# A change to a kernel

A Trainium2 kernel in raw Bass. Each change is traced through the code before it is run; then its result is given, and at the end why.

## The inputs

From the reference program:

~~~python
D_MODEL = 1024
BATCH = 1
SEQ = 256
DEPTH = 2
GRID_W = 64
CTX_LEN = 256
N_MOD = 6
NORM_EPS = 1e-6
ROPE_BASE = 10000.0
Q_BLOCK = 128
MLA_HEADS = 8
MLA_HEAD_DIM = D_MODEL // 16
MLA_ROPE_DIM = D_MODEL // 32
MLA_Q_RANK = 3 * D_MODEL // 8
MLA_KV_RANK = D_MODEL // 4
MLA_W = MLA_HEADS * MLA_HEAD_DIM
DIFF_HEADS = 4
DIFF_HEAD_DIM = D_MODEL // 16
DIFF_W = DIFF_HEADS * 2 * DIFF_HEAD_DIM
MIX_W = MLA_W + DIFF_W
IN_SIZES = (MLA_Q_RANK, MLA_KV_RANK, MLA_ROPE_DIM, DIFF_W, DIFF_W, DIFF_W)
IN_SPLITS = (384, 640, 672, 1184, 1696)
PROJ_W = 2208
PEER_HEADS = 8
PEER_TOPK = 16
N_KEYS = 128
N_EXPERTS = N_KEYS * N_KEYS
PEER_KEY_DIM = D_MODEL // 4
PEER_KEY_HALF = PEER_KEY_DIM // 2
PEER_CHUNK = 128
kernel_name = 'hybrid_mla_diffattn_peer_dit'
_drawn_inputs = setup_inputs
def setup_inputs(seed: int = 0) -> dict:
    key = jax.random.key(seed)
    ks = jax.random.split(key, 23)
    nrm = jax.random.normal
    f32 = jnp.float32
    L, D = DEPTH, D_MODEL
    def w(k, shape, fan_in):
        return nrm(k, shape, f32) * (fan_in ** -0.5)
    def gain(k, shape):
        return 1.0 + 0.02 * nrm(k, shape, f32)
    return dict(
        x=nrm(ks[0], (BATCH, SEQ, D), f32),
        c=nrm(ks[1], (BATCH, D), f32),
        ctx=nrm(ks[2], (BATCH, CTX_LEN, D), f32),
        c_ctx=nrm(ks[3], (D,), f32),
        norm_attn_g=gain(ks[4], (L, D)),
        norm_ffn_g=gain(ks[5], (L, D)),
        w_ada=0.5 * w(ks[6], (L, D, N_MOD * D), D),
        b_ada=0.01 * nrm(ks[7], (L, N_MOD * D), f32),
        w_in=w(ks[8], (L, D, PROJ_W), D),
        mla_q_norm_g=gain(ks[9], (L, MLA_Q_RANK)),
        mla_wq_up=w(ks[10], (L, MLA_Q_RANK, MLA_HEADS * MLA_HEAD_DIM), MLA_Q_RANK),
        mla_wq_rope=w(ks[11], (L, MLA_Q_RANK, MLA_HEADS * MLA_ROPE_DIM), MLA_Q_RANK),
        mla_kv_norm_g=gain(ks[12], (L, MLA_KV_RANK)),
        mla_wk_up=w(ks[13], (L, MLA_KV_RANK, MLA_W), MLA_KV_RANK),
        mla_wv_up=w(ks[14], (L, MLA_KV_RANK, MLA_W), MLA_KV_RANK),
        diff_lambda=0.1 * nrm(ks[15], (L, 4, DIFF_HEAD_DIM), f32),
        diff_subnorm_g=gain(ks[16], (L, 2 * DIFF_HEAD_DIM)),
        w_out=w(ks[17], (L, MIX_W, D), MIX_W),
        peer_wq=w(ks[18], (L, D, PEER_HEADS * PEER_KEY_DIM), D),
        peer_subkeys=w(ks[19], (L, 2, N_KEYS, PEER_KEY_HALF), PEER_KEY_HALF),
        peer_u=w(ks[20], (L, N_EXPERTS, D), D),
        peer_v=0.5 * nrm(ks[21], (L, N_EXPERTS, D), f32),
        final_norm_g=gain(ks[22], (D,)),
    )
def setup_inputs(seed=0):
    import zlib
    import numpy as np
    out = dict(_drawn_inputs(seed))
    spreads = {}
    factors = {'norm_attn_g': 6.419,
     'norm_ffn_g': 3.151,
     'b_ada': 2.713,
     'mla_q_norm_g': 8.0,
     'mla_wq_rope': 2.784,
     'mla_kv_norm_g': 8.0,
     'diff_lambda': 6.64,
     'diff_subnorm_g': 5.899,
     'final_norm_g': 2.818}
    for name, (base, spread) in spreads.items():
        noise = np.random.default_rng([zlib.crc32(name.encode()), seed]).standard_normal(out[name].shape)
        drawn = base * np.exp(spread * noise) if base else spread * noise
        out[name] = __import__('jax').numpy.asarray(drawn.astype(out[name].dtype))
    for name, factor in factors.items():
        out[name] = (out[name] * factor).astype(out[name].dtype)
    return out
~~~

## The kernel

This version passes the check below. Parts that the changes do not touch are left out, as marked.

~~~python
import math
from contextlib import ExitStack
import concourse.bass as bass
# ... lines 4 to 9 stand in the diff
P = 128
D = 1024
KD = D // P
DEPTH = 2
# ... lines 14 to 19 left out
PH, TOPK, NK = 8, 16, 128
SLOTS = PH * TOPK
W = 512
NA = 3
NB = 3
WSLOTS = 5
KP = 2
HP, HW = 4, 256
GROUP = 32
# ... lines 29 to 32 left out
RING = 8
# ... lines 34 to 37 left out
AHEAD = 16
BOTH = (0, 1)
THREE = (0, 1, 2)
CTX, LAT = 0, 1
# ... lines 42 to 45 left out
LOWEST = -3.0e38
# ... lines 47 to 55 left out
def front(l, g, ts, keys=True, queries=True):
    out = []
    for some in (ts[:2], ts[2:]):
        out += [("stat", l, g, t, 1) for t in some] + [("norm", l, g, t, 1) for t in some]
    names = (["qd"] if queries else []) + (["kd", "vd"] if keys else []) + (["cq"] if queries else []) + (["kv"] if keys else [])
    prior = None
    for n in names:
        if (prior, n) == ("qd", "cq"):
            out.append(("turn", l, g, prior, ts))
            prior = None
        out += [("in", l, g, n, ts, part) for part in range(PARTS)]
        if prior and prior != "vd":
            out.append(("turn", l, g, prior, ts))
        if n in ("cq", "kv"):
            out.append(("root", l, g, n, ts))
        prior = n
    out.append(("turn", l, g, prior, ts))
    if queries:
        out += [("up", l, g, "q", ts), ("up", l, g, "r", ts)]
    if keys:
        out.append(("up", l, g, "k", ts))
    if queries:
        out.append(("turn", l, g, "q", ts))
    if keys:
        out += [("up", l, g, "v", ts), ("turn", l, g, "k", ts)]
    return out
def attention(l, g, t):
    out = [("attn", l, g, t, i) for i in range(-1, MH + DH + 2)]
    return out + [("gates", l, g, t), ("hnorm", l, g, t), ("heads", l, g, t)]
def outward(l, g, ts):
    out = [("out", l, g, n, ts, part) for n in range(2) for part in range(PARTS)]
    out += [("stat", l, g, t, 2) for t in ts]
# ... lines 88 to 110 stand in the diff
    return s[0] in ("gates", "hnorm", "heads") or (s[0] == "out" and s[3] == 0)
def products(l, n):
    return [("ada", l, n, q) for q in range(SPAN)]
def modulation(l, vectors):
    out = []
    for n in vectors:
# ... lines 117 to 123 stand in the diff
    for n, s in enumerate(first):
        out.append(s)
        done += cost(s)
        if holds(s) or splits_pick(s):
            continue
        to = done * len(second) // total
        out += second[at:to]
# ... lines 131 to 147 stand in the diff
    total = sum(cost(s) for s in background)
    seen = set(placed)
    def step():
        nonlocal at
        out.append(stream[at])
        seen.add(stream[at])
        at += 1
    def picked(s):
        if s[0] != "slots":
            return True
        at = (s[1] * SLOTS + s[2] + AHEAD) // TOPK * TOPK
        if at >= 6 * SLOTS or s[1] < 4 <= at // SLOTS:
            at = s[1] * SLOTS + SLOTS - TOPK
        return any(at in picks_of(p) for p in seen)
    for n, s in enumerate(background):
        for c in needed(s):
            while c not in seen:
                step()
        out.append(s)
        done += cost(s)
        to = done * len(stream) // total
        while at < to and picked(stream[at]) and not (stream[at][0] == "close" and (holds(s) or keeps_gates(s) or splits_pick(s))):
            step()
        seen.add(s)
    out.append(("picked", len(placed)))
    while at < len(stream):
        assert picked(stream[at]), stream[at]
        step()
    return out
# ... lines 177 to 183 left out
def spans(plan):
    out = []
    for s in plan:
        if s[0] == "slots" and out and out[-1][0] == "slots" and out[-1][1] == s[1] and out[-1][3] == s[2]:
            out[-1] = ("slots", s[1], out[-1][2], s[3])
        else:
            out.append(s)
# ... lines 191 to 226 stand in the diff
        for c in needed(s):
            assert at[c] < at[s], "a block is closed too late"
    return spans(plan)
# ... lines 230 to 233 left out
    return stage[0] in COST and not any(at <= slot[1] * SLOTS + slot[2] + AHEAD for at in picks_of(stage))
def late(plan):
    out, before, no = [], {}, 0
    for s in plan:
# ... lines 238 to 241 left out
        for i in range(s[2], s[3]):
            slot, at, jumped = ("slots", s[1], i, i + 1), len(out), 0
# ... lines 244 to 249 left out
    at = {s: n for n, s in enumerate(out)}
# ... lines 251 to 283 left out
class Ring:
    def __init__(self, banks):
        self.banks, self.n = banks, 0
    def next(self):
        self.n += 1
        return self.banks[(self.n - 1) % len(self.banks)], self.n
# ... lines 290 to 297 left out
def backbone(nc, a, out):
    ctx = ExitStack()
    with ctx:
        def sb(name, shape, dt=F32):
            return ctx.enter_context(nc.sbuf_tensor(name, shape, dt))
        def sem(name):
            return ctx.enter_context(nc.semaphore(name))
        X = sb("X", [P, TILES, D])
        H2 = sb("H2", [P, HB, D])
        HT = sb("HT", [P, KD, 2 * P])
# ... lines 308 to 314 left out
        WT = sb("WT", [P, WSLOTS, KP, W])
        SCR = sb("SCR", [P, 4096])
        ACC = sb("ACC", [P, D])
        IDX = sb("IDX", [P, HB, SLOTS], U32)
        GATE = sb("GATE", [P, HB, SLOTS])
# ... lines 320 to 325 stand in the diff
        ST = sb("ST", [P, 2, KD])
        MOD = sb("MOD", [P, DEPTH, MODS, 2])
        SKT = sb("SKT", [P, DEPTH * 2, P])
# ... lines 329 to 347 left out
        SV = sb("SV", [P, 2, TOPK])
        SI = sb("SI", [P, 2, TOPK], U32)
        SIF = sb("SIF", [P, 2, TOPK])
        TS = sb("TS", [P, 2, TOPK])
# ... lines 352 to 359 left out
        DOT = sb("DOT", [P, RING])
        GEL = sb("GEL", [P, 4])
        WEI = sb("WEI", [P, 4])
        SK = SCR[:, 2048:2048 + DEPTH * 2 * P].rearrange("p (i n) -> p i n", n=P)
        LM = SCR[:, 2560:3072].rearrange("p (l f n) -> p l f n", l=DEPTH, f=4)
# ... lines 365 to 371 stand in the diff
        XN = SCR[:, 0:2 * D].rearrange("p (t n) -> p t n", t=2)
        ROT = SCR[:, 0:W]
        TMP = SCR[:, D:D + 4 * W].rearrange("p (s n) -> p s n", s=4)
        ASM = SCR[:, D:4096].rearrange("p (s h n) -> p s h n", s=4, h=MH)
        PR = SCR[:, 0:2048].rearrange("p (r c n) -> p r c n", r=2, c=2)
        PT = SCR[:, 2048:3072].rearrange("p (r n) -> p r n", r=2)
        O = SCR[:, 3072:4096]
        YT = SCR[:, D:D + 2 * W].rearrange("p (s n) -> p s n", s=2)
        GROW = SCR[:, D + 2 * W:D + 3 * W]
        WK = SCR[:, D:D + 256].rearrange("p (c n) -> p c n", c=2)
# ... lines 382 to 388 stand in the diff
        banks_b = [ctx.enter_context(nc.psum_tensor(f"PB{i}", [P, W], F32)) for i in range(NB)]
        VSUM = [ctx.enter_context(nc.psum_tensor(f"VS{i}", [P, W], F32)) for i in range(2)]
        consts_in, tables_in = sem("consts_in"), sem("tables_in")
        x_in = [sem(f"x_in{g}") for g in range(2)]
        fg_in = sem("fg_in")
        piece_in = [sem(f"piece_in{i}") for i in range(WSLOTS)]
# ... lines 395 to 401 stand in the diff
        wide_ready = sem("wide_ready")
        ada_added = sem("ada_added")
        mrow_ready = sem("mrow_ready")
        mod_ready = sem("mod_ready")
        lam_sums, lam_exps = sem("lam_sums"), sem("lam_exps")
        x_ready = [sem(f"x_ready{t}") for t in range(TILES)]
        root_ready = sem("root_ready")
        rs_ready = sem("rs_ready")
        xn_ready = sem("xn_ready")
        ss_ready, sq_ready = sem("ss_ready"), sem("sq_ready")
        tmp_ready = sem("tmp_ready")
        negmax_ready, exp_ready, mixed_ready = sem("negmax_ready"), sem("exp_ready"), sem("mixed_ready")
        o_ready = sem("o_ready")
        gd_ready = sem("gd_ready")
        top_ready, topexp_ready = sem("top_ready"), sem("topexp_ready")
        idx_ready = [sem(f"idx_ready{t}") for t in range(2)]
        landed = [sem(f"landed{j}") for j in range(RING)]
        fix_set, pool_step = sem("fix_set"), sem("pool_step")
        dots_ready, gelu_ready, wei_ready, diag_ready = (sem("dots_ready"), sem("gelu_ready"), sem("wei_ready"),
                                                          sem("diag_ready"))
        used_pe, used_dve = sem("used_pe"), sem("used_dve")
        vsum_read = sem("vsum_read")
        acc_zero = sem("acc_zero")
        y_ready, stored = sem("y_ready"), sem("stored")
        dve_step, act_step = sem("dve_step"), sem("act_step")
# ... lines 427 to 442 left out
        def pieces(stage):
            kind, l = stage[0], (stage[1] if len(stage) > 1 else 0)
            if kind == "in":
# ... lines 446 to 454 stand in the diff
                w, c0, ks = a[name][l], 0, (0, k)
            else:
                return []
# ... lines 458 to 462 left out
        def _(sp):
# ... lines 464 to 468 left out
            for t in range(2):
                sp.dma_start(X[:, t, :], xt[t]).then_inc(x_in[CTX], 16)
            sp.wait_ge(staged_in[STAGED[5]], 16)
            n = 0
            for stage in PLAN:
# ... lines 474 to 480 stand in the diff
                    for t in range(2, TILES):
                        sp.dma_start(X[:, t, :], xt[t]).then_inc(x_in[LAT], 16)
# ... lines 483 to 491 left out
        def _(pool):
            def unit(b, u, par, fixed):
# ... lines 494 to 539 left out
            for b in range(6):
# ... lines 541 to 550 left out
                with pool.Fori(1 if b == 0 else 0, PH) as head:
                    pool.wait_ge(idx_ready[t % 2], head + (heads_before + 1))
# ... lines 553 to 556 left out
        def _(pe):
            tick = Ticks()
            ra, rb = Ring(banks_a), Ring(banks_b)
            npiece = [0]
            owed = []
            def release():
                while owed:
                    s, n, count = owed.pop()
                    pe.wait_ge(s, n)
                    pe.sem_inc(piece_used, count)
            def fill_a():
                bank, n = ra.next()
                if n > NA:
                    pe.wait_ge(emptied_a, n - NA)
                return bank
            def fill_b():
                bank, n = rb.next()
                if n > NB:
                    pe.wait_ge(emptied_b, n - NB)
                return bank
            def piece():
                n = npiece[0]
# ... lines 579 to 593 stand in the diff
                nc.tensor.transpose(bank[:, P:P + 2 * MODS], BROW, IDN[0:2 * MODS, 0:2 * MODS]).then_inc(filled_a, 1)
            def tables(_):
                pe.wait_ge(tables_in, TABLES_ALL)
                bank = fill_b()
                turn_tiles(bank, [SK[:, i, :] for i in range(4)], P).then_inc(filled_b, 1)
            def ada(stage):
# ... lines 600 to 608 left out
                for k in range(KP):
                    for half in range(2):
                        rows = slice((2 * half + k) * GROUP, (2 * half + k + 1) * GROUP)
                        last = nc.tensor.matmul(VSUM[no % 2][rows, :], WIDE[:, KP * q + k, :], w[:, k, half * W:(half + 1) * W],
                                                start=(q == 0), stop=(q == SPAN - 1))
                last.then_inc(staged_used if q < SPAN - 1 else ada_filled, 1)
            def adat(stage):
# ... lines 616 to 618 left out
                for k in range(4):
                    last = nc.tensor.matmul(bank[:, 4 * k:4 * k + 4], MROW[:, no % 2, k * P:(k + 1) * P], SEL, start=True,
                                            stop=True)
                last.then_inc(filled_a, 1)
# ... lines 623 to 629 left out
            def back(stage):
# ... lines 631 to 635 left out
            def product(stage):
                kind, l, g, name, ts, part = stage
# ... lines 638 to 645 left out
                for t, bank in zip(ts, held["banks"]):
                    for k in range(KP * part, KP * part + KP):
                        last = nc.tensor.matmul(bank[:, 0:n], ht(k, t), w[:, k % KP, 0:n],
# ... lines 649 to 657 left out
            def gate_rows():
                pe.wait_ge(gd_ready, tick("gd"))
                bank = fill_a()
                for k in range(4):
                    last = nc.tensor.matmul(bank[:, k * P:(k + 1) * P], ONES[:, :], GD[:, k, :], start=True, stop=True)
                last.then_inc(filled_a, 1)
            def up(stage):
# ... lines 665 to 668 left out
                for k in range(kn):
                    if k % KP == 0:
                        w = piece()
                    for t, bank in zip(ts, banks):
                        last = nc.tensor.matmul(bank[:, 0:n], ht(k0 + k, t), w[:, k % KP, 0:n],
# ... lines 674 to 681 left out
            def turn(stage):
                _, l, g, what, ts = stage
                for t in ts:
# ... lines 685 to 690 left out
                    else:
                        src = TMP[:, tmp_slot(what, ts) + t, :]
                        cols = {"qd": 4, "kd": 4, "cq": 3, "kv": 2}[what]
                        bank = fill_b()
                        turn_tiles(bank, [src[:, k * P:(k + 1) * P] for k in range(cols)], P).then_inc(filled_b, 1)
            def attn(stage):
                _, l, g, t, i = stage
                keys = 2 * P if g == CTX else 4 * P
# ... lines 699 to 701 left out
                if i + 1 < MH + DH:
                    h = i + 1
                    for c in range(1 if h < MH else 2):
# ... lines 705 to 710 left out
                        nc.tensor.matmul(bank[:, 0:keys], q, k, start=True, stop=True).then_inc(filled_b, 1)
                if i >= 2:
# ... lines 713 to 717 left out
                    for k in range(keys // P):
                        last = nc.tensor.matmul(bank[:, 0:n], PT[:, h % 2, k * P:(k + 1) * P], v[:, k, :],
                                                start=(k == 0), stop=(k == keys // P - 1))
                    last.then_inc(filled_a, 1)
                if 1 <= i <= MH + DH:
                    h = i - 1
                    bank = fill_a()
                    if h < MH:
                        pe.wait_ge(exp_ready, tick.so_far("heads") + 1)
# ... lines 727 to 729 left out
                    turn_tiles(bank, [PR[:, h % 2, 0, k * P:(k + 1) * P] for k in range(keys // P)], P)\
                        .then_inc(filled_a, 1)
                    turned.append(ra.n)
            turned = []
            held = {}
            def heads(stage):
                pe.wait_ge(o_ready, tick("o"))
                for half in range(2):
# ... lines 738 to 774 stand in the diff
                    ins = nc.tensor.matmul(VSUM[n][:, :], DIAG[:, i, :], EXPERT[:, j, D + n * W:D + (n + 1) * W],
                                           start=first, stop=last_one)
                ins.then_inc(used_pe, 1)
            def slots(stage):
                _, b, i0, i1 = stage
                for kind, v0, v1 in parts_of(i0, i1):
# ... lines 781 to 786 left out
                    elif v0 % 4 < BY_PE:
                        if v0 == 0 and b > 0:
                            pe.wait_ge(vsum_read, 2 * b)
                        apply((b * QUADS + v0 // 4) * BY_PE + v0 % 4, v0 % 4, slot_no(b, v0) % RING, first=(v0 == 0),
                              last_one=(v0 == SLOTS - 1 - (4 - BY_PE)))
                        release()
            def close(stage):
# ... lines 794 to 800 stand in the diff
                    do[stage[0]](stage)
        @block.scalar
        def _(act):
            tick = Ticks()
            rb = Ring(banks_b)
# ... lines 806 to 810 left out
            def from_b():
                bank, n = rb.next()
                act.wait_ge(filled_b, n)
                return bank
            def consts(_):
                act.wait_ge(cols_set, 1)
                nc.scalar.activation(ST[:, :, :].rearrange("p c k -> p (c k)"), COL[:, 0, 0:2 * KD], ACT.Silu)\
                    .then_inc(silu_done, 1)
            def tables(_):
                bank = from_b()
                nc.scalar.copy(SKT[:, :, :].rearrange("p i n -> p (i n)"), bank[:, :]).then_inc(emptied_b, 1)
                act.wait_ge(lam_sums, 2 * DEPTH)
                nc.scalar.activation(LE[:, :], LS[:, :], ACT.Exp).then_inc(lam_exps, 1)
            def adae(stage):
                no = VECTORS.index(stage[1:3])
                act.wait_ge(ada_filled, no + 1)
                nc.scalar.copy(MROW[:, no % 2, :], VSUM[no % 2][:, :]).then_inc(mrow_ready, 1)
# ... lines 828 to 840 left out
            def norm(stage):
# ... lines 842 to 845 left out
                for half in range(2):
                    bank = from_b()
                    for k in range(4):
                        j = at + 4 * half + k
                        last = nc.scalar.activation(ht(4 * half + k, t), bank[:, k * P:(k + 1) * P], ACT.Identity, scale=MOD[:, l, j, m:m + 1],
# ... lines 851 to 858 left out
            def turn(stage):
                _, l, g, what, ts = stage
                for t in ts:
                    keys = slice((2 * g + t) * P, (2 * g + t + 1) * P)
                    mine = slice(t * P, (t + 1) * P)
# ... lines 864 to 869 left out
                    elif what in ("qd", "kd"):
                        dst, at = (QTD, mine) if what == "qd" else (KTD, keys)
                        bank = from_b()
                        nc.scalar.copy(dst[:, :, at], bank[:, :].rearrange("p (h n) -> p h n", h=4))\
                            .then_inc(emptied_b, 1)
                    else:
                        k0, kn, r = (0, 3, R_QN + 3 * l) if what == "cq" else (3, 2, R_KN + 2 * l)
                        bank = from_b()
                        for k in range(kn):
                            last = nc.scalar.activation(ht(k0 + k, t), bank[:, k * P:(k + 1) * P], ACT.Copy,
                                                        scale=COL[:, 0, r + k:r + k + 1])
                        last.then_inc(emptied_b, 1)
            def attn(stage):
                _, l, g, t, i = stage
                keys = 2 * P if g == CTX else 4 * P
                h = i + 1
                if h < MH + DH:
                    act.wait_ge(negmax_ready, tick("negmax"))
                    for c in range(1 if h < MH else 2):
# ... lines 889 to 892 left out
                        ins.then_inc(emptied_b, 1)
                    act.wait_ge(emptied_b, rb.n)
                    act.sem_inc(exp_ready, 1)
            def hnorm(stage):
                act.wait_ge(ss_ready, tick("ss"))
                nc.scalar.activation(SQ[:, :], SS[:, :], ACT.Sqrt, scale=1.0 / P, bias=EPST[:, :]).then_inc(sq_ready, 1)
            def heads(stage):
                _, l, g, t = stage
                for half in range(2):
                    bank = from_b()
                    src = bank[:, :].rearrange("p (h n) -> p h n", h=4)
                    dst = HT[:, 4 * half:4 * half + 4, t * P:(t + 1) * P]
                    if half == 0:
# ... lines 906 to 925 stand in the diff
                nc.scalar.activation(TE[:, t, :], TS[:, t, :], ACT.Exp, bias=NT[:, t:t + 1],
                                     accum_out=TSUM[:, t:t + 1]).then_inc(topexp_ready, 1)
            def weigh(no, mine, i, j, gate):
                one = slice(i, i + 1)
                act.wait_ge(dots_ready, no + 1)
                nc.scalar.activation(GEL[:, one], DOT[:, j:j + 1], ACT.Gelu).then_inc(gelu_ready, 1)
                act.wait_ge(gelu_ready, no + 1)
                nc.scalar.activation(WEI[:, one], GEL[:, one], ACT.Copy, scale=gate).then_inc(wei_ready, 1)
                if i < BY_PE:
                    act.wait_ge(wei_ready, no + 1)
                    if not isinstance(mine, int) or mine >= BY_PE:
                        act.wait_ge(used_pe, mine - BY_PE + 1)
                    nc.scalar.activation(DIAG[:, i, :], IDN[:, :], ACT.Copy, scale=WEI[:, one]).then_inc(diag_ready, 1)
            def slots(stage):
                _, b, i0, i1 = stage
                for kind, v0, v1 in parts_of(i0, i1):
# ... lines 942 to 946 left out
                    else:
                        weigh(slot_no(b, v0), (b * QUADS + v0 // 4) * BY_PE + v0 % 4, v0 % 4, slot_no(b, v0) % RING,
                              GATE[:, b % HB, v0:v0 + 1])
            def last_(stage):
                t = stage[1]
                act.wait_ge(x_ready[2 + t], 4)
# ... lines 953 to 959 stand in the diff
                    do[stage[0]](stage)
        @block.vector
        def _(dve):
            tick = Ticks()
            ra, rb = Ring(banks_a), Ring(banks_b)
# ... lines 965 to 969 left out
            def from_a():
                bank, n = ra.next()
                dve.wait_ge(filled_a, n)
                return bank
            def tt(o, x, y, op):
                return nc.vector.tensor_tensor(o, x, y, op)
# ... lines 976 to 981 stand in the diff
                dve.wait_ge(cols_set, 1)
                link(nc.vector.tensor_copy(COL[:, 1, :], bank[:, P:P + 2 * MODS]))
# ... lines 984 to 1010 left out
            def adat(stage):
# ... lines 1012 to 1037 left out
            def back(stage):
# ... lines 1039 to 1058 left out
            def in_(stage):
                _, l, g, what, ts, part = stage
# ... lines 1061 to 1143 left out
            def attn(stage):
                _, l, g, t, i = stage
                keys = 2 * P if g == CTX else 4 * P
# ... lines 1147 to 1182 left out
            def hnorm(stage):
# ... lines 1184 to 1190 left out
                tt(od, od, RS[:, :].unsqueeze(2).to_broadcast([P, DH, P]), ALU.mult).then_inc(o_ready, 1)
            def heads(stage):
                rb.next()
                rb.next()
            def diagonals(l, g, which, n):
                at = (2 if which == 1 else 5) * KD + 4 * n
                m = 1 - g
                tt(GD[:, :, :], IDN[:, :].unsqueeze(1).to_broadcast([P, 4, P]),
                   MOD[:, l, at:at + 4, m:m + 1].to_broadcast([P, 4, P]), ALU.mult).then_inc(gd_ready, 1)
            def gates(stage):
                _, l, g, t = stage
                diagonals(l, g, 1, 0)
            def out_(stage):
                _, l, g, n, ts, part = stage
# ... lines 1205 to 1212 left out
                for t in ts:
                    bank = from_a()
                    x = X[:, 2 * g + t, n * W:(n + 1) * W]
                    tt(YT[:, t, :], bank[:, :], GROW, ALU.mult).then_inc(emptied_a, 1)
                    dve.wait_ge(emptied_a, ra.n)
# ... lines 1218 to 1239 stand in the diff
                return steps[0]
            def after(n):
                dve.wait_ge(dve_step, n)
            def top(t):
                bank = from_a()
                s = [bank[:, c * P:(c + 1) * P] for c in range(2)]
                low = [mark(nc.vector.max(SV[:, c, 0:8], s[c])) for c in range(2)]
                rest = []
                for c in range(2):
                    after(low[c])
                    rest.append(mark(nc.vector.match_replace(WK[:, c, :], SV[:, c, 0:8], s[c], LOWEST)))
                high = []
                for c in range(2):
                    nc.vector.max_index(SI[:, c, 0:8], SV[:, c, 0:8], s[c])
                for c in range(2):
                    after(rest[c])
                    high.append(mark(nc.vector.max(SV[:, c, 8:16], WK[:, c, :])))
                for c in range(2):
                    after(high[c])
                    found = mark(nc.vector.max_index(SI[:, c, 8:16], SV[:, c, 8:16], WK[:, c, :]))
                free_a()
                sums = mark(tt(CAND.rearrange("p (i j) -> p i j", i=TOPK), SV[:, 0, :].unsqueeze(2).to_broadcast([P, TOPK, TOPK]),
                               SV[:, 1, :].unsqueeze(1).to_broadcast([P, TOPK, TOPK]), ALU.add))
                after(found)
                nc.vector.tensor_copy(SIF[:, :, :], SI[:, :, :])
                after(sums)
                low = mark(nc.vector.max(TS[:, t, 0:8], CAND))
                after(low)
                rest = mark(nc.vector.match_replace(CANW, TS[:, t, 0:8], CAND, LOWEST))
                nc.vector.max_index(POS[:, 0:8], TS[:, t, 0:8], CAND)
                after(rest)
                high = mark(nc.vector.max(TS[:, t, 8:16], CANW))
                nc.vector.tensor_scalar(NT[:, t:t + 1], TS[:, t, 0:1], -1.0, None, ALU.mult).then_inc(top_ready, 1)
                after(high)
                after(mark(nc.vector.max_index(POS[:, 8:16], TS[:, t, 8:16], CANW)))
            def experts(l, g, h, t):
                b = blocks_of(l, g)[t]
                nc.vector.tensor_scalar(AB[:, 0, :], POS[:, :], 4, None, ALU.logical_shift_right)
                after(mark(nc.vector.tensor_scalar(AB[:, 1, :], POS[:, :], 15, None, ALU.bitwise_and)))
                after(mark(nc.vector.tensor_copy(ABF[:, :, :], AB[:, :, :])))
                hot = [mark(tt(HOT[:, c], ABF[:, c, :].unsqueeze(2).to_broadcast([P, TOPK, TOPK]),
                               IOTA[:, :].unsqueeze(1).to_broadcast([P, TOPK, TOPK]), ALU.is_equal)) for c in range(2)]
                keys = []
                for c in range(2):
                    after(hot[c])
                    keys.append(mark(tt(HOT[:, c], HOT[:, c], SIF[:, c, :].unsqueeze(1).to_broadcast([P, TOPK, TOPK]), ALU.mult)))
                for c in range(2):
                    after(keys[c])
                    found = mark(nc.vector.tensor_reduce(PICK[:, c, :], HOT[:, c], AX_X, ALU.add))
                dve.wait_ge(topexp_ready, tick("topexp"))
                inverted = mark(nc.vector.reciprocal(TINV[:, t:t + 1], TSUM[:, t:t + 1]))
                after(found)
                nth = order_of(l, g, t).index(h)
                at = slice(nth * TOPK, (nth + 1) * TOPK)
                both = mark(nc.vector.scalar_tensor_tensor(out=PICK[:, 0, :], in0=PICK[:, 0, :], scalar=float(NK),
                                                           in1=PICK[:, 1, :], op0=ALU.mult, op1=ALU.add))
                after(inverted)
                nc.vector.tensor_scalar(GATE[:, b % HB, at], TE[:, t, :], TINV[:, t:t + 1], None, ALU.mult)
                after(both)
                nc.vector.tensor_scalar(IDX[:, b % HB, at], PICK[:, 0, :], float(l * NK * NK), None, ALU.add)\
                    .then_inc(idx_ready[t], 1)
                dve.wait_ge(idx_ready[t], PH * (b // 2) + nth + 1)
# ... lines 1302 to 1312 left out
            def slots(stage):
# ... lines 1314 to 1329 left out
            def close(stage):
# ... lines 1331 to 1335 left out
                rows = [from_a()]
# ... lines 1337 to 1352 left out
            def last_(stage):
                t = stage[1]
                invert()
                dve.wait_ge(fg_in, 16)
                x = X[:, 2 + t, :]
                nc.vector.scalar_tensor_tensor(out=x, in0=x, scalar=NR[:, :], in1=X[:, 0, :], op0=ALU.mult,
# ... lines 1359 to 1365 stand in the diff
                    do[stage[0]](stage)
_INS = ["x", "c", "ctx", "c_ctx", "norm_attn_g", "norm_ffn_g", "w_ada", "b_ada", "w_in", "mla_q_norm_g", "mla_wq_up",
        "mla_wq_rope", "mla_kv_norm_g", "mla_wk_up", "mla_wv_up", "diff_lambda", "diff_subnorm_g", "w_out", "peer_wq",
        "peer_subkeys", "final_norm_g"]
def rope_table(np, width, seq=256, grid=64, base=10000.0):
# ... lines 1371 to 1399 left out
~~~

## The check

Each version is built for the chip and then run in the instruction-level simulator with its race detector on. The run must end, and the outputs must be finite and agree with the reference within bounds. A version can fail by a data race, a semaphore race, a deadlock, NaN or inf, wrong values, a read of memory that it has not written, or a refusal by the build. The simulator fills memory that was never written with NaN and refuses most reads of bytes that still belong to an earlier tile.

## Change 1, to the kernel above

~~~diff
--- before.py
+++ after.py
@@ -4,6 +4,7 @@
 from concourse import mybir
 F32 = mybir.dt.float32
 U32 = mybir.dt.uint32
+BF16 = mybir.dt.bfloat16
 ALU = mybir.AluOpType
 ACT = mybir.ActivationFunctionType
 AX_X = mybir.AxisListType.X
@@ -88,23 +89,33 @@
     for t in ts:
         out += [("norm", l, g, t, 2), ("back", l, g, t)]
     return out
-ALONE = {(0, CTX): PH, (0, LAT): 6, (1, LAT): PH}
+SOON = ((0,), (1,), (2, 3), (4, 5, 6, 7))
+FOURS = ((0, 1, 2, 3), (4, 5, 6, 7))
+def alone(groups, t):
+    return [(heads, (t,)) for heads in groups]
+GROUPS = {(0, CTX, 0): alone(SOON, 0), (0, CTX, 1): alone(FOURS, 1), (0, LAT, 0): alone(((0, 1), (2, 3, 4, 5)), 0),
+          (0, LAT, 1): [((6, 7), BOTH)] + alone(((0, 1), (2, 3, 4, 5)), 1),
+          (1, LAT, 0): alone(SOON, 0), (1, LAT, 1): alone(FOURS, 1)}
 def order_of(l, g, t):
-    n = 0 if t == 0 else ALONE[l, g]
-    return [*range(n, PH), *range(n)]
-def pick(l, g, heads):
-    out, prev = [], None
-    for n, head in enumerate([*heads, None]):
-        cur = head and (*head, n % 2)
-        out += [("pick", l, g, prev, cur), ("more", l, g, prev, cur)]
-        if prev and len(prev[1]) > 1:
-            out += [("also", l, g, prev, 1), ("then", l, g, prev, 1)]
-        prev = cur
+    mine = GROUPS[l, g, t] + (GROUPS[l, g, 1] if t == 0 else [])
+    return [h for heads, ts in mine if t in ts for h in heads]
+def queries(l, g, group):
+    return [("query", l, g, group, part) for part in range(2 * len(group[0]))]
+def pick(l, g, t):
+    out, groups = queries(l, g, GROUPS[l, g, t][0]), GROUPS[l, g, t]
+    for n, (heads, ts) in enumerate(groups):
+        more, units = queries(l, g, groups[n + 1]) if n + 1 < len(groups) else [], []
+        for h in heads:
+            one = (h, heads, ts)
+            if len(ts) == 1:
+                units += [[("pick", l, g, one, ts[0])], [("more", l, g, one, ts[0])]]
+            else:
+                units.append([("pick", l, g, one, ts[0]), ("more", l, g, one, ts[0]), ("also", l, g, one, 1), ("then", l, g, one, 1)])
+        for i, unit in enumerate(units):
+            out += unit + more[i * len(more) // len(units):(i + 1) * len(more) // len(units)]
     return out
-def pick_apart(l, g):
-    n = ALONE[l, g]
-    return (pick(l, g, [(h, (0,)) for h in range(n)]),
-            pick(l, g, [(h, BOTH) for h in range(n, PH)] + [(h, (1,)) for h in range(n)]))
+def upto(stages, h):
+    return max(n for n, s in enumerate(stages) if s[0] in ("more", "then") and s[3][0] == h) + 1
 def holds(s):
     return s[0] in ("in", "out") and s[-1] < PARTS - 1
 def keeps_gates(s):
@@ -117,7 +128,7 @@
         out += products(l, n) + [("adae", l, n), ("adat", l, n)]
     return out
 def splits_pick(s):
-    return s[0] in ("pick", "more") and s[3] is not None and len(s[3][1]) > 1
+    return s[0] in ("pick", "more") and len(s[3][2]) > 1
 def mingle(first, second):
     out, at, done = [], 0, 0
     total = sum(cost(s) for s in first)
@@ -131,17 +142,16 @@
         at = max(at, to)
     return out + second[at:]
 COST = {"stat": (45, 0), "norm": (50, 0), "in": (0, 20), "turn": (0, 10), "root": (5, 5), "up": (0, 25), "attn": (35, 0),
-        "hnorm": (20, 0), "heads": (20, 0), "gates": (10, 0), "out": (0, 22), "back": (20, 0), "pick": (45, 0), "more": (40, 0), "also": (45, 0), "then": (40, 0),
+        "hnorm": (20, 0), "heads": (20, 0), "gates": (10, 0), "out": (0, 22), "back": (20, 0), "query": (6, 0), "pick": (40, 0), "more": (36, 0), "also": (45, 0), "then": (40, 0),
         "ada": (18, 0), "adae": (4, 0), "adat": (10, 0), "mod": (5, 0)}
 PER_TILE = {"in": 4, "turn": 4, "root": 4, "up": 4, "out": 4}
 def cost(s):
     each, per_tile = COST[s[0]]
     return each + per_tile * (len(s[PER_TILE[s[0]]]) if s[0] in PER_TILE else 0)
 def picks_of(stage):
-    if stage[0] not in ("more", "then") or stage[3] is None:
+    if stage[0] not in ("more", "then"):
         return []
-    _, l, g, (h, ts, r), _ = stage
-    t = ts[0] if stage[0] == "more" else stage[4]
+    _, l, g, (h, heads, ts), t = stage
     return [blocks_of(l, g)[t] * SLOTS + TOPK * order_of(l, g, t).index(h)]
 def weave(placed, background, stream):
     out, at, done = [], 0, 0
@@ -191,36 +201,39 @@
     return out
 def stream_of(b, first=0, last=SLOTS):
     return [("slots", b, i, i + 1) for i in range(first, last)] + ([("close", b)] if last == SLOTS else [])
+NOW = 6
 def make_plan():
     start = front(0, CTX, BOTH)
     plan = [("consts",), ("wide", 0)] + start[:2] + [("tables",)] + modulation(0, (0,)) + products(0, 1)
     plan += [("adae", 0, 1), start[2], ("adat", 0, 1), ("mod", 0, 1)] + start[3:]
-    attend, leave, first = attention(0, CTX, 0), outward(0, CTX, (0,)), pick_apart(0, CTX)[0]
+    attend, leave, first = attention(0, CTX, 0), outward(0, CTX, (0,)), pick(0, CTX, 0)
     plan += mingle(attend[:-2], modulation(0, (2, 3, 4))) + [("mod", 0, 2)]
     plan += attend[-2:-1] + products(0, 5) + [("adae", 0, 5)] + attend[-1:] + [("adat", 0, 5)]
-    plan += leave[:-2] + products(1, 0) + [("adae", 1, 0), leave[-2], ("adat", 1, 0)] + products(1, 1)[:1] + first[:4]
+    plan += leave[:-2] + products(1, 0) + [("adae", 1, 0), leave[-2], ("adat", 1, 0)] + products(1, 1)[:1] + first[:NOW]
     plan += products(1, 1)[1:] + [("adae", 1, 1), ("adat", 1, 1), ("mod", 1, 1), leave[-1]]
-    rest = attention(0, CTX, 1) + outward(0, CTX, (1,)) + pick_apart(0, CTX)[1] + front(0, LAT, BOTH) + attention(0, LAT, 0)
-    alone, others = pick_apart(0, LAT)
-    plan += weave(plan, first[4:] + rest + outward(0, LAT, (0,)) + alone[:6], stream_of(0) + stream_of(1, 0, SLOTS - AHEAD))
-    joint = 2 + 4 * (PH - ALONE[0, LAT])
-    rest = alone[6:] + attention(0, LAT, 1) + outward(0, LAT, (1,)) + others[:joint]
+    rest = attention(0, CTX, 1) + outward(0, CTX, (1,)) + pick(0, CTX, 1) + front(0, LAT, BOTH) + attention(0, LAT, 0)
+    picks, others = pick(0, LAT, 0), pick(0, LAT, 1)
+    now = upto(picks, 1)
+    plan += weave(plan, first[NOW:] + rest + outward(0, LAT, (0,)) + picks[:now], stream_of(0) + stream_of(1, 0, SLOTS - AHEAD))
+    joint, two = upto(others, 7), upto(others, 1)
+    rest = picks[now:] + attention(0, LAT, 1) + outward(0, LAT, (1,)) + others[:joint]
     plan += weave(plan, rest, stream_of(1, SLOTS - AHEAD) + stream_of(2, 0, SLOTS - 2 * AHEAD))
-    plan += weave(plan, others[joint:joint + 4], stream_of(2, SLOTS - 2 * AHEAD))
+    plan += weave(plan, others[joint:two], stream_of(2, SLOTS - 2 * AHEAD))
     fronts = front(1, CTX, THREE, queries=False) + front(1, LAT, (0,), keys=False)
-    plan += weave(plan, others[joint + 4:] + fronts, stream_of(3, 0, SLOTS - RING))
+    plan += weave(plan, others[two:] + fronts, stream_of(3, 0, SLOTS - RING))
     plan += stream_of(3, SLOTS - RING)
     plan.insert(plan.index(("close", 3)), ("wide", 1))
     keys, attend, leave = front(1, LAT, (1,), queries=False), attention(1, LAT, 0), outward(1, LAT, (0,))
-    first, picks = pick_apart(1, LAT)
+    first, picks = pick(1, LAT, 0), pick(1, LAT, 1)
+    now = upto(picks, 1)
     g1, sh2, sc2 = products(1, 2), products(1, 3), products(1, 4)
     plan += keys[:1] + g1 + [("adae", 1, 2), keys[1]] + sh2[:2] + keys[2:2 + PARTS] + [("adat", 1, 2)] + keys[2 + PARTS:]
     plan += attend[:MH + 1] + [sh2[2], attend[MH + 1], sh2[3], ("adae", 1, 3), attend[MH + 2], sc2[0], attend[MH + 3]]
     plan += [("adat", 1, 3), sc2[1]] + attend[MH + 4:-1] + sc2[2:] + [("adae", 1, 4), attend[-1], ("adat", 1, 4), ("mod", 1, 2)]
-    plan += leave[:-2] + products(1, 5) + [("adae", 1, 5), leave[-2], ("adat", 1, 5)] + first[:4] + leave[-1:]
-    rest = first[4:] + front(1, LAT, (1,), keys=False) + attention(1, LAT, 1) + outward(1, LAT, (1,)) + picks[:6]
+    plan += leave[:-2] + products(1, 5) + [("adae", 1, 5), leave[-2], ("adat", 1, 5)] + first[:NOW] + leave[-1:]
+    rest = first[NOW:] + front(1, LAT, (1,), keys=False) + attention(1, LAT, 1) + outward(1, LAT, (1,)) + picks[:now]
     plan += weave(plan, rest, stream_of(4, 0, SLOTS - AHEAD))
-    plan += weave(plan, picks[6:], stream_of(4, SLOTS - AHEAD) + [("last", 0)] + stream_of(5, 0, SLOTS - 2 * AHEAD))
+    plan += weave(plan, picks[now:], stream_of(4, SLOTS - AHEAD) + [("last", 0)] + stream_of(5, 0, SLOTS - 2 * AHEAD))
     plan += stream_of(5, SLOTS - 2 * AHEAD) + [("last", 1)]
     at = {s: n for n, s in enumerate(plan)}
     for s in plan:
@@ -320,6 +333,7 @@
         FIX = sb("FIX", [P, 2, UNIT], U32)
         IDN = sb("IDN", [P, P])
         ONES = sb("ONES", [P, P])
+        ZERO = sb("ZERO", [P, P], BF16)
         GD = sb("GD", [P, 4, P])
         DIAG = sb("DIAG", [P, BY_PE, P])
         COL = sb("COL", [P, 2, 2 * MODS])
@@ -365,7 +379,6 @@
         ROW = SCR[0:ROWS, 1024:1024 + P]
         BROW = SCR[0:2 * MODS, 1536:1536 + P]
         LT = SCR[:, 3072:3072 + 2 * DEPTH * DD].rearrange("p (i n) -> p i n", n=DD)
-        WTP = WT[:, :, :, :].rearrange("p s k n -> p s (k n)").rearrange("p s (k n) -> p s k n", k=HP)
         WIDE = EXPERT[:, KEEP, 0:KD * GROUP].rearrange("p (k n) -> p k n", n=GROUP)
         SEL = EXPERT[:, KEEP, 512:516]
         MROW = EXPERT[:, KEEP, D:2 * D].rearrange("p (r n) -> p r n", r=2)
@@ -382,7 +395,9 @@
         CAND = SCR[:, D + 256:D + 512]
         CANW = SCR[:, D + 512:D + 768]
         HOT = SCR[:, D + 1024:D + 1536].rearrange("p (c s n) -> p c s n", c=2, s=TOPK)
-        QP = SCR[:, 3072:4096].rearrange("p (r c n) -> p r c n", r=2, c=2)
+        QP = SCR[:, 3072:4096]
+        def whole_rows(slot, rows):
+            return WT[:, slot, :, :].rearrange("p k n -> p (k n)").rearrange("p (k n) -> p k n", k=rows)
         def ht(k, t):
             return HT[:, k, t * P:(t + 1) * P] if t < 2 else QTD[:, k // 2, k % 2 * P:(k % 2 + 1) * P]
         banks_a = [ctx.enter_context(nc.psum_tensor(f"PA{i}", [P, W], F32)) for i in range(NA)]
@@ -395,7 +410,7 @@
         piece_used = sem("piece_used")
         filled_a, emptied_a = sem("filled_a"), sem("emptied_a")
         filled_b, emptied_b = sem("filled_b"), sem("emptied_b")
-        cols_set = sem("cols_set")
+        cols_set, zero_set = sem("cols_set"), sem("zero_set")
         silu_done = sem("silu_done")
         staged_in = [sem(f"staged_in{j}") for j in range(RING)]
         staged_used, ada_filled = sem("staged_used"), sem("ada_filled")
@@ -446,9 +461,10 @@
                 w, (c0, n), ks = a["w_in"][l], CHUNKS[stage[3]], (KP * stage[5], KP * stage[5] + KP)
             elif kind == "out":
                 w, (c0, n), ks = a["w_out"][l], (stage[3] * W, W), (KP * stage[5], KP * stage[5] + KP)
-            elif kind == "pick" and stage[4]:
-                v, h = a["peer_wq"][l].rearrange("(k p) n -> p k n", p=P), stage[4][0]
-                return [(v[:, k:k + HP, h * HW:(h + 1) * HW], HP, HW) for k in range(0, KD, HP)]
+            elif kind == "query":
+                v, (heads, _), part = a["peer_wq"][l].rearrange("(k p) n -> p k n", p=P), stage[3], stage[4]
+                rows = HP // len(heads)
+                return [(v[:, rows * part:rows * part + rows, heads[0] * HW:(heads[-1] + 1) * HW], rows, len(heads) * HW)]
             elif kind == "up":
                 name, n, k = {"q": ("mla_wq_up", MH * MD, 3), "r": ("mla_wq_rope", MH * RD, 3),
                               "k": ("mla_wk_up", MH * MD, 2), "v": ("mla_wv_up", MH * MD, 2)}[stage[3]]
@@ -474,7 +490,7 @@
                 for src, k, cols in pieces(stage):
                     if n >= WSLOTS:
                         sp.wait_ge(piece_used, n - WSLOTS + 1)
-                    to = WTP[:, n % WSLOTS, :, :] if k == HP else WT[:, n % WSLOTS, 0:k, 0:cols]
+                    to = whole_rows(n % WSLOTS, k) if stage[0] == "query" else WT[:, n % WSLOTS, 0:k, 0:cols]
                     sp.dma_start(to, src).then_inc(piece_in[n % WSLOTS], 16)
                     n += 1
                 if stage == ("out", 0, CTX, 0, (0,), 0):
@@ -579,15 +595,16 @@
                 npiece[0] += 1
                 pe.wait_ge(piece_in[n % WSLOTS], 16 * (n // WSLOTS + 1))
                 return WT[:, n % WSLOTS, :, :]
-            def head_piece():
+            def query_piece(rows):
                 n = npiece[0]
                 piece()
-                return WTP[:, n % WSLOTS, :, :]
+                return whole_rows(n % WSLOTS, rows)
             def turn_tiles(bank, srcs, rows):
                 for i, s in enumerate(srcs):
                     last = nc.tensor.transpose(bank[0:rows, i * P:(i + 1) * P], s, IDN[:, :])
                 return last
             def consts(_):
+                pe.wait_ge(zero_set, 1)
                 pe.wait_ge(consts_in, CONSTS_ALL)
                 bank = fill_a()
                 nc.tensor.transpose(bank[:, 0:ROWS], ROW, IDN[0:ROWS, 0:ROWS])
@@ -738,37 +755,41 @@
                     bank = fill_b()
                     turn_tiles(bank, [O[:, (4 * half + k) * P:(4 * half + k + 1) * P] for k in range(4)], P)\
                         .then_inc(filled_b, 1)
+            def query(stage):
+                _, l, g, (heads, ts), part = stage
+                rows, width = HP // len(heads), len(ts) * P
+                mine = slice(ts[0] * P, (ts[-1] + 1) * P)
+                release()
+                if part == 0:
+                    pe.wait_ge(emptied_b, rb.n)
+                    held["sums"] = [fill_b() for n in range(-(-2 * len(heads) * width // W))]
+                    held["queries", heads, ts] = rb.n
+                    for bank in held["sums"]:
+                        nc.tensor.matmul(bank[:, :], ZERO[:, :], ZERO[:, 0:1].to_broadcast([P, W]), start=True, stop=False)
+                w = query_piece(rows)
+                for i in range(2 * len(heads)):
+                    bank, at = held["sums"][i * width // W], i * width % W
+                    full = at + width == W or i == 2 * len(heads) - 1
+                    for k in range(rows):
+                        n = rows * part + k
+                        last = nc.tensor.matmul(bank[:, at:at + width], w[:, k, i * P:(i + 1) * P], HT[:, n, mine], start=False,
+                                                stop=(n == KD - 1 and full))
+                    if n == KD - 1 and full:
+                        last.then_inc(filled_b, 1)
+                if part < 2 * len(heads) - 1:
+                    last.then_inc(piece_used, 1)
+                else:
+                    owed.append((filled_b, rb.n, 1))
             def pick_(stage):
-                _, l, g, prev, cur = stage
-                release()
-                if prev is None:
-                    pe.wait_ge(emptied_b, rb.n)
-                else:
-                    h, ts, r = prev
-                    pe.wait_ge(emptied_b, held["queries", 1])
-                    for t in ts:
-                        bank = fill_a()
-                        for c in range(2):
-                            last = nc.tensor.matmul(bank[:, c * P:(c + 1) * P], QP[:, r, c, t * P:(t + 1) * P],
-                                                    SKT[:, 2 * l + c, :], start=True, stop=True)
-                        last.then_inc(filled_a, 1)
-                if cur is not None:
-                    held["w"] = [head_piece() for k in range(0, KD, HP)]
-                    key_query(cur, 0)
-            def more(stage):
-                cur = stage[4]
-                if cur is not None:
-                    key_query(cur, 1)
-                    owed.append((filled_b, rb.n, KD // HP))
-            def key_query(cur, c):
-                h, ts, r = cur
-                mine = slice(ts[0] * P, (ts[-1] + 1) * P)
-                bank = fill_b()
-                for k in range(KD):
-                    last = nc.tensor.matmul(bank[:, mine], held["w"][k // HP][:, k % HP, c * P:(c + 1) * P], HT[:, k, mine],
-                                            start=(k == 0), stop=(k == KD - 1))
-                last.then_inc(filled_b, 1)
-                held["queries", c] = rb.n
+                _, l, g, (h, heads, ts), _ = stage
+                pe.wait_ge(emptied_b, held["queries", heads, ts])
+                for t in range(len(ts)):
+                    bank = fill_a()
+                    for c in range(2):
+                        at = ((2 * heads.index(h) + c) * len(ts) + t) * P
+                        last = nc.tensor.matmul(bank[:, c * P:(c + 1) * P], QP[:, at:at + P], SKT[:, 2 * l + c, :], start=True,
+                                                stop=True)
+                    last.then_inc(filled_a, 1)
             def apply(no, i, j, first=False, last_one=False):
                 pe.wait_ge(diag_ready, no + 1)
                 for n in range(2):
@@ -794,7 +815,7 @@
                 for n in range(2):
                     gate_rows()
             do = {"consts": consts, "tables": tables, "ada": ada, "adat": adat, "norm": norm, "back": back, "in": product, "out": product,
-                  "up": up, "turn": turn, "attn": attn, "heads": heads, "pick": pick_, "more": more, "slots": slots,
+                  "up": up, "turn": turn, "attn": attn, "heads": heads, "query": query, "pick": pick_, "slots": slots,
                   "close": close}
             for stage in PLAN:
                 if stage[0] in do:
@@ -906,20 +927,14 @@
                         nc.scalar.copy(dst, src).then_inc(emptied_b, 1)
                     else:
                         nc.scalar.activation(dst, src, ACT.Copy, scale=SUBG[:, l:l + 1]).then_inc(emptied_b, 1)
-            def pick_(stage):
-                key_query(stage[4], 0)
+            def query(stage):
+                _, l, g, (heads, ts), part = stage
+                if part == 2 * len(heads) - 1:
+                    cols = 2 * len(heads) * len(ts) * P
+                    for at in range(0, cols, W):
+                        bank, n = from_b(), min(W, cols - at)
+                        nc.scalar.copy(QP[:, at:at + n], bank[:, 0:n]).then_inc(emptied_b, 1)
             def more(stage):
-                _, l, g, prev, cur = stage
-                if prev is not None:
-                    gate_exps(prev[1][0])
-                key_query(cur, 1)
-            def key_query(cur, c):
-                if cur is not None:
-                    h, ts, r = cur
-                    mine = slice(ts[0] * P, (ts[-1] + 1) * P)
-                    bank = from_b()
-                    nc.scalar.copy(QP[:, r, c, mine], bank[:, mine]).then_inc(emptied_b, 1)
-            def then(stage):
                 gate_exps(stage[4])
             def gate_exps(t):
                 act.wait_ge(top_ready, tick("top"))
@@ -953,7 +968,7 @@
                 tick("norm")
                 mean_square(2 + t, XN[:, t, :])
             do = {"consts": consts, "tables": tables, "adae": adae, "stat": stat, "norm": norm, "root": root, "turn": turn, "attn": attn,
-                  "hnorm": hnorm, "heads": heads, "pick": pick_, "more": more, "then": then, "slots": slots,
+                  "hnorm": hnorm, "heads": heads, "query": query, "more": more, "then": more, "slots": slots,
                   "last": last_}
             for stage in late(PLAN):
                 if stage[0] in do:
@@ -976,6 +991,7 @@
             def consts(_):
                 nc.vector.memset(EPST[:, :], EPS)
                 nc.vector.memset(ONES[:, :], 1.0)
+                nc.vector.memset(ZERO[:, :], 0.0).then_inc(zero_set, 1)
                 dve.wait_ge(consts_in, CONSTS_ALL)
                 bank = from_a()
                 nc.vector.tensor_copy(COL[:, 0, 0:ROWS], bank[:, 0:ROWS]).then_inc(cols_set, 1)
@@ -1218,22 +1234,16 @@
                     ins = tt(x, x, YT[:, t, :], ALU.add)
                     if n == 1:
                         ins.then_inc(x_ready[2 * g + t], 1)
+            def query(stage):
+                _, l, g, (heads, ts), part = stage
+                if part == 2 * len(heads) - 1:
+                    for at in range(0, 2 * len(heads) * len(ts) * P, W):
+                        rb.next()
             def pick_(stage):
-                _, l, g, prev, cur = stage
-                if cur is not None:
-                    rb.next()
-                    rb.next()
-                if prev is not None:
-                    top(prev[1][0])
+                top(stage[4])
             def more(stage):
-                _, l, g, prev, cur = stage
-                if prev is not None:
-                    experts(l, g, prev[0], prev[1][0])
-            def also(stage):
-                top(stage[4])
-            def then(stage):
-                _, l, g, prev, t = stage
-                experts(l, g, prev[0], t)
+                _, l, g, (h, heads, ts), t = stage
+                experts(l, g, h, t)
             def mark(ins):
                 steps[0] += 1
                 ins.then_inc(dve_step, 1)
@@ -1359,7 +1369,7 @@
                                                op1=ALU.mult).then_inc(y_ready, 1)
             do = {"consts": consts, "tables": tables, "wide": wide, "adat": adat, "mod": mod, "stat": stat, "norm": norm, "back": back,
                   "in": in_, "out": out_, "gates": gates, "up": up, "root": root, "turn": turn, "attn": attn,
-                  "hnorm": hnorm, "heads": heads, "pick": pick_, "more": more, "also": also, "then": then, "slots": slots,
+                  "hnorm": hnorm, "heads": heads, "query": query, "pick": pick_, "more": more, "also": pick_, "then": more, "slots": slots,
                   "close": close, "last": last_}
             for stage in late(PLAN):
                 if stage[0] in do:
~~~

### Trace

1. Hunks in order.
 - Top: `BF16` added.
 - `GROUPS`, `order_of`, `queries`, `pick`, `upto` replace `ALONE` and `pick_apart`. Stages become ("query", l, g, (heads, ts), part) and ("pick"/"more"/"also"/"then", l, g, (h, heads, ts), t).
 - `splits_pick`, `COST` and `picks_of` follow the new tuples.
 - `make_plan`: new cuts `NOW`, `now`, `joint`, `two`.
 - SBUF: `ZERO` [128,128] bf16 added; `WTP` becomes `whole_rows`; `QP` becomes a flat 1024-column view of SCR 3072:4096. New semaphore `zero_set`.
 - SP: one piece per query part.
 - PE: `query` accumulates in held B banks; `pick_` only scores.
 - ACT: `query` copies banks to QP; `more` does the exps.
 - DVE: memset of ZERO; `query` only advances the B ring; `pick_` and `more` are simplified.

2. Pieces. `rows = HP // len(heads)` with HP=4 gives 4, 2, 1 for 1, 2, 4 heads. Parts are `2*len(heads)`, so 2, 4, 8, and rows × parts = 8 = KD each time. Source shapes are [128,4,256], [128,2,512], [128,1,1024]. `whole_rows(slot, rows)` splits the 1024 columns of a slot into the same shapes. Heads in each group are contiguous, so `heads[0]*HW:(heads[-1]+1)*HW` is exact. SP and PE walk the same plan, one piece per part, and PE waits `piece_in` through `piece()`. It closes.

3. Banks. Widths: one tile 128, BOTH 256. Columns are 256, 512, 1024 for alone groups and 1024 for (6,7) BOTH. PE takes ceil(cols/512) = 1, 1, 2, 2 banks; ACT and DVE loop `range(0, cols, W)`, the same counts. NB=3 suffices. PE claims them at part 0 and ACT advances its ring at the last part: could another B user fall between? Queries of the next group are interleaved only with pick units, which use `fill_a`. `close` shows `gate_rows` and `from_a`, both ring A.

4. The plan cuts, checked for a group left open across a B user. `first[:6]` for SOON is q0, q1, pick 0, q0', more 0, q1': group (1,) is complete before `adat` and `back`. `upto(picks, 1)` for (0, LAT, 0) stops after more of head 1, leaving query parts 6 and 7 of (2,3,4,5) open, but the next weave begins with `picks[now:]`, so only slots and closes intervene. `others[:joint]` leaves two parts of (0,1) open and `others[joint:two]` starts with them; `others[two:]` starts with the last two of (2,3,4,5), before `fronts`. `picks[now:]` of (1, LAT, 1) continues similarly, with ("last", 0), for which PE has no entry. No B ring skew.

5. Accumulation. Do several column regions in one bank clear each other? The Trainium skill's PSUM page says `first_mm` clears bits over the whole bank on the written quadrants. Here only `matmul(bank[:, :], ZERO[:, :], ZERO[:, 0:1].to_broadcast([P, W]), start=True, stop=False)` has start; it writes zeros to all 512 columns and sets all bits. Every product has `start=False` and adds. For 4 heads, part 0 touches i=0..7 (banks 0,0,0,0,1,1,1,1); part 7 ends with n=7. `stop` is set only in each bank's last region; that page says `last_mm` has no observable effect. The bf16 zero pair and the fp32 products both write fp32 PSUM, and each operand pair is of one dtype. It holds.

6. Signals. `filled_b` rises when n == 7 and `full`: for 1 head at i=1; for 4 heads at i=3 and i=7; for BOTH with 2 heads at i=1 and i=3. That is one per bank. On earlier parts `last` carries `piece_used`; on the final part it carries `filled_b`, and the piece is owed with `rb.n`, freed by the next `release()`. Could dropping `release()` from `pick_` starve SP? One piece outstanding leaves four of five slots loadable, and the next query releases first. Some other callers of release are in left-out lines; the shown apply path in slots releases. No cycle is visible.

7. QP is now single: can ACT overwrite it before PE finishes scoring? The last query part of the next group follows the last unit of the present group (slice end `len(more)`). For (2,3) before (4..7): four units, two parts each, the final two after more of head 3. PE therefore issues pick of head 3 before the part that raises `filled_b`. The tensor engine page of the Trainium skill states that matmuls start and complete in program order, so the copy follows the reads. For (6,7) BOTH, pick of head 7 reads both tiles before the last two parts. Reading side: PE waits `held["queries", heads, ts]`, the count of that group's last bank. No race.

8. QP indices. The copy puts product i at column i·width. Pick reads ((2·idx+c)·len(ts)+t)·128. Head 7, c=1, t=1 BOTH: (3·2+1)·128 = 896; product i=3 at 768, tile 1 at 896. They match. Last read ends at 1024.

9. QP overlaps O, ASM and LT. PE's transposes of O precede the queries, and ACT waits a later `filled_b`. On leaving pick, DVE has waited `filled_a` of the last score before it can write O. ACT's PR writes wait `negmax_ready` from DVE. Tail stages more then stat keep the former order; the stat waits are left out.

10. HT: do queries read it after rewriting begins? ACT rewrites HT after a later `filled_b` from transposes issued behind the queries, so in-order completion covers it.

11. A ring and heads. PE pick for BOTH fills two A banks; DVE consumes by pick (t=0) and also (t=1). A close between is barred by `splits_pick` on pick and more, whose `s[3][2]` is ts. ACT `more` uses `stage[4]`, 0 or 1, in the same order as DVE's top. TS and NT of tile t are rewritten only after experts waited `topexp_ready`. `order_of` for (0, LAT, 1) is 6,7,0..5, matching emission and `idx_ready`.

12. Weave assertions. Block 1 slot 112 needs 256: head 0 of block 2, placed in weave 1. Block 2 slot 95 needs 352: nth 6, head 6, in `others[:joint]`. Block 2 slot 112 needs 384: head 6 of tile 1, also there. Block 4 slot 111 needs 624, nth 7, present. None fires.

13. `zero_set`: DVE memsets before its wait on `consts_in`, and PE waits it first in consts; no cycle. ZERO adds 256 bytes per partition. `late` can jump slots past query stages, but its limits are left out; the picks guard is printed and adapted through `picks_of`.

14. Forecast: nothing followed fails. The riskiest access is ACT's overwrite of the single QP; it is closed by the last query part standing after the last pick, with `filled_b` on its final matmul. Residual doubt lies in `late`, `needed` and stat, whose lines are left out.

Verdict before the run: it passes the check (chance of passing: 80 in 100).

### Result

The version passed the check. It also gave the right result on a Trainium2 chip.

## Why change 1 passed

A near version deadlocked:

~~~text
DeadlockException: Deadlock detected!
simulate(): machine quiescent with 17 timeline(s) still parked — deadlock:
  core 0 I-13909: parked on SemWait { wait: SyncWait { sync_type: semaphore, id: 111, ant_name: Some("filled_a"), wait_mode: sem_ge_imm, wait_value: Some(61), wait_reg: None }, receive_overhead_ns: 7 }
  core 0 I-169: parked on SemWait { wait: SyncWait { sync_type: semaphore, id: 110, ant_name: Some("piece_used"), wait_mode: sem_ge_imm, wait_value: Some(47), wait_reg: None }, receive_overhead_ns: 0 }
[cut]
~~~

From that version to this one:

~~~diff
--- before.py
+++ after.py
@@ -764,5 +764,5 @@
                     pe.wait_ge(emptied_b, rb.n)
                     held["sums"] = [fill_b() for n in range(-(-2 * len(heads) * width // W))]
-                    held["queries"] = rb.n
+                    held["queries", heads, ts] = rb.n
                     for bank in held["sums"]:
                         nc.tensor.matmul(bank[:, :], ZERO[:, :], ZERO[:, 0:1].to_broadcast([P, W]), start=True, stop=False)
@@ -783,5 +783,5 @@
             def pick_(stage):
                 _, l, g, (h, heads, ts), _ = stage
-                pe.wait_ge(emptied_b, held["queries"])
+                pe.wait_ge(emptied_b, held["queries", heads, ts])
                 for t in range(len(ts)):
                     bank = fill_a()
~~~

The easiest place to break is the count that `pick_` waits on. `pick` interleaves the next group's query parts with the present group's picks. For heads (2,3) before (4,5,6,7), four units share eight parts, so parts 0 to 3 stand ahead of the pick of head 3. Part 0 already claims two B banks and stores `rb.n`.

With the single entry `held["queries"]`, head 3 then waits for `emptied_b` to count those new banks. ACT empties them only after `filled_b`, which the final part raises, and PE issues that part after this pick. PE blocks itself. `held["queries", heads, ts]` keeps the older count, which the finished copies already satisfy.

The message fits. Taking `PARTS` as 4 (KD / KP; its line is left out), PE uses 20 "in" pieces, 6 "up", 8 "out", 8 query parts for (0,), (1,), (2,3), then 4 parts: 46. All are released, so SP's wait for `piece_used` 47 is never met. The wait for `filled_a` 61 is likely DVE's `top` for head 3. The rule comes from the code: a wait must not need an increment that the same in-order queue issues later.

The trace in hindsight. Step 7 decided it: it recounts two parts per unit, places the pick of head 3 before the part that raises `filled_b`, and says PE waits on "the count of that group's last bank". It used this order to protect QP, not to ask whether part 0 of the next group could replace that count, which is what the near version did. Step 6's "No cycle is visible" is true but came without that test, and step 14 ranked the QP overwrite as riskiest instead. Steps 9, 13 and 14 left the stat waits, `late` and `needed` open; the pass settles them for the simulator, and the chip run gave the right result.

To carry over. When a change issues a later group's first stages between an earlier group's last readers, check that each saved semaphore count is kept per group; a shared entry can make a reader wait for work queued behind it on its own engine.
